# A change to a kernel

A Trainium2 kernel in raw Bass. Each change is traced through the code before it is run; then its result is given, and at the end why.

## The inputs

From the reference program:

~~~python
D_MODEL = 1024
BATCH = 1
SEQ = 1024
DEPTH = 1
DEC_BATCH = 8
DEC_SEQ = 1
PAST_LEN = 1024
PAGE_SIZE = 128
HEAD_DIM = 64
H_FOX = 6
H_SB = 6
FOX_W = H_FOX * HEAD_DIM
SB_W = H_SB * HEAD_DIM
D_LRU = D_MODEL - FOX_W - SB_W
LRU_BLOCKS = 4
LRU_BW = D_LRU // LRU_BLOCKS
LRU_C = 8.0
LRU_CONV = 4
D_FF = 2816
FFN_CONV = 3
Q_BLOCK = 128
DN_ALPHA = (2 * DEPTH) ** 0.25
DN_BETA = (8 * DEPTH) ** -0.25
LN_EPS = 1e-5
FGATE_BIAS = 3.0
IN_SIZES = (FOX_W, FOX_W, FOX_W, H_FOX, SB_W, SB_W, SB_W, D_LRU, D_LRU)
IN_SCALES = (1.0, 1.0, DN_BETA, 1.0, 1.0, 1.0, DN_BETA, 1.0, 1.0)
IN_SPLITS = tuple(int(v) for v in np.cumsum(IN_SIZES)[:-1])
kernel_name = "hybrid_fox_sb_rglru_step"
~~~

The reference program's inputs, by name, type and shape:

~~~text
x_prompt: float32 [1, 1024, 1024]
x_sample: float32 [8, 1, 1024]
cache_fox_k: float32 [1, 80, 128, 6, 64]
cache_fox_v: float32 [1, 80, 128, 6, 64]
cache_fox_logf: float32 [1, 80, 128, 6]
cache_sb_k: float32 [1, 80, 128, 6, 64]
cache_sb_v: float32 [1, 80, 128, 6, 64]
state_lru_h: float32 [1, 8, 256]
state_lru_conv: float32 [1, 8, 3, 256]
state_ffn_conv: float32 [1, 8, 2, 2816]
page_table: int32 [8, 8]
c_prompt: float32 [1, 1024]
c_sample: float32 [8, 1024]
w_ada: float32 [1, 1024, 6144]
b_ada: float32 [1, 6144]
w_in: float32 [1, 1024, 2822]
b_fgate: float32 [1, 6]
w_lru_conv: float32 [1, 4, 256]
b_lru_conv: float32 [1, 256]
w_rgate: float32 [1, 4, 64, 64]
b_rgate: float32 [1, 256]
w_igate: float32 [1, 4, 64, 64]
b_igate: float32 [1, 256]
lru_lambda: float32 [1, 256]
w_out: float32 [1, 1024, 1024]
ln1_g: float32 [1, 1024]
ln1_b: float32 [1, 1024]
w_up: float32 [1, 1024, 5632]
w_ffn_conv: float32 [1, 3, 2816]
b_ffn_conv: float32 [1, 2816]
w_down: float32 [1, 2816, 1024]
ln2_g: float32 [1, 1024]
ln2_b: float32 [1, 1024]
~~~

## The kernel

This version passes the check below. Parts that the changes do not touch are left out, as marked.

~~~python
import concourse.bass as bass
from concourse import mybir
from concourse.alu_op_type import AluOpType as ALU
from contextlib import ExitStack
F32 = mybir.dt.float32
F32R = mybir.dt.float32r
I32 = mybir.dt.int32
ACT = mybir.ActivationFunctionType
AX = mybir.AxisListType
ds = bass.ds
P = 128
def hybrid_step(nc, i, o):
    SEQ, D = i["x_prompt"].shape[1:]
    NB = i["x_sample"].shape[0]
    TOK = SEQ + NB
    NCH = 3
    CH = TOK // NCH
    KT = D // P
    TT = SEQ // P
    HD = i["cache_fox_k"].shape[4]
    H = i["cache_fox_k"].shape[3]
    W = H * HD
    WT = W // P
    DL = i["state_lru_h"].shape[2]
    LT = DL // P
    DFF = i["w_down"].shape[1]
    FT = DFF // P
    NPG = i["page_table"].shape[1]
    NPOOL = i["cache_fox_k"].shape[1]
    NC = NB + 1
    FQ, FK, FV, FG = 0, W, 2 * W, 3 * W
    SQ = FG + H
    SK, SV, XR = SQ + W, SQ + 2 * W, SQ + 3 * W
    XG = XR + DL
# ... lines 35 to 37 left out
    with ExitStack() as ctx:
        def sb(name, shape, dt=F32):
            return ctx.enter_context(nc.sbuf_tensor(name, shape, dt))
        def sem(name):
            return ctx.enter_context(nc.semaphore(name))
        def sems(name, n):
            return [sem(f"{name}{k}") for k in range(n)]
        qk_scr = nc.dram_tensor("qk_scr", [2, 2 * W, SEQ], F32).ap()
        f_scr = nc.dram_tensor("f_scr", [4, H, SEQ], F32).ap()
        sq_scr = nc.dram_tensor("sq_scr", [NB, 2 * W], F32).ap()
        psA = ctx.enter_context(nc.psum_tensor("psA", [P, 3, 512], F32))
        psB = ctx.enter_context(nc.psum_tensor("psB", [P, 3, 512], F32))
        psT = ctx.enter_context(nc.psum_tensor("psT", [P, 2, 512], F32))
        proj_ps = (psA, psB)
        ident = sb("ident", [P, P])
        acts_hi = sb("acts_hi", [P, KT, TOK], F32R)
        acts_lo = sb("acts_lo", [P, KT, TOK], F32R)
        modT = sb("modT", [P, 6 * KT, NC])
        NVA = 6 * KT + 4 * LT + 4 * LT + 2 * KT
        NVB = 4 * FT
        NVC = NB * 3 * LT + NB * LT
        NVD = NB * 2 * FT
# ... lines 60 to 64 left out
        misc = sb("misc", [P, TOK])
# ... lines 66 to 70 left out
        def sbA(name, shape, dt=F32):
            return stA.enter_context(nc.sbuf_tensor(name, shape, dt))
# ... lines 73 to 85 left out
        A_ADA = 0
        A_WLC = 6 * KT
        A_BLC = A_WLC + 4 * LT
        A_BR = A_BLC + LT
        A_BI = A_BR + LT
        A_LAM = A_BI + LT
        A_L1G = A_LAM + LT
        A_L1B = A_L1G + KT
        A_WFC = NVA
        A_BFC = NVA + 3 * FT
        A_SLC = NVA + NVB
        A_SLH = A_SLC + NB * 3 * LT
        A_SFC = NVA + NVB + NVC
        st = ExitStack()
        def sb1(name, shape, dt=F32):
            return st.enter_context(nc.sbuf_tensor(name, shape, dt))
# ... lines 102 to 111 left out
        def sb2(name, shape, dt=F32):
            return st2.enter_context(nc.sbuf_tensor(name, shape, dt))
# ... lines 114 to 118 left out
        def sb3(name, shape, dt=F32):
            return st3.enter_context(nc.sbuf_tensor(name, shape, dt))
# ... lines 121 to 128 left out
        def sb4(name, shape, dt=F32):
            return st4.enter_context(nc.sbuf_tensor(name, shape, dt))
        k_st = sb4("k_st", [P, 2, SEQ], F32R)
        v_raw = sb4("v_raw", [P, 2, TT, HD])
        v_st = sb4("v_st", [P, 2, TT, 2 * HD], F32R)
        o_low = misc[:, 0:512]
        o_sum = misc[:, 512:1024]
        st5 = ExitStack()
        def sb5(name, shape, dt=F32):
            return st5.enter_context(nc.sbuf_tensor(name, shape, dt))
        fq_rows = sb5("fq_rows", [P, 2, SEQ], F32R)
        fk_rows = sb5("fk_rows", [P, 2, SEQ], F32R)
        probs = sb5("probs", [P, 3, SEQ])
        pt_hi = sb5("pt_hi", [P, 2, TT, P], F32R)
        pt_lo = sb5("pt_lo", [P, 2, TT, P], F32R)
        row_max = sb5("row_max", [P, 16])
        row_sum = sb5("row_sum", [P, 16])
        row_inv = sb5("row_inv", [P, 16])
        st5.close()
        st6 = ExitStack()
        def sb6(name, shape, dt=F32):
            return st6.enter_context(nc.sbuf_tensor(name, shape, dt))
# ... lines 151 to 159 left out
        def sb7(name, shape, dt=F32):
            return st7.enter_context(nc.sbuf_tensor(name, shape, dt))
# ... lines 162 to 194 left out
        def sb8(name, shape, dt=F32):
            return st8.enter_context(nc.sbuf_tensor(name, shape, dt))
# ... lines 197 to 203 left out
        GMAX = 6
        GROUPS = []
# ... lines 206 to 209 left out
        def sb9(name, shape, dt=F32):
            return st9.enter_context(nc.sbuf_tensor(name, shape, dt))
# ... lines 212 to 220 left out
        def sbB(name, shape, dt=F32):
            return stB.enter_context(nc.sbuf_tensor(name, shape, dt))
# ... lines 223 to 327 left out
        f_t = sem("f_t")
        f_h = sem("f_h")
        f_l = sem("f_l")
        f_o = sem("f_o")
        o_c = sem("o_c")
        o_x = sem("o_x")
        o_h = sem("o_h")
        o_l = sem("o_l")
        b_z = sem("b_z")
        b_c = sem("b_c")
        b_m = sem("b_m")
        b_e = sem("b_e")
        b_l = sem("b_l")
# ... lines 341 to 348 left out
        k_raw = w_raw[:, 2:4].rearrange("p a k n -> p a (k n)")
        q_hi = w_hi[:].rearrange("p a k n -> p a (k n)")
        q_lo = w_lo[:].rearrange("p a k n -> p a (k n)")
        F_STEPS = 2 * TT
        F_USES = [(s, b) for s in range(F_STEPS) for b in range(1 if s % TT < 4 else 2)]
        F_N = len(F_USES)
        def f_cum(s):
            return sum(1 for x, _ in F_USES if x <= s)
        B_ONE = [(c, kb, max(0, kb * P - 512 * c)) for c in range(2) for kb in range(4 * c + 3, -1, -1)]
        B_STEPS = [(par,) + x for x in B_ONE for par in range(2)]
        B_N = len(B_STEPS)
        B_LAST = [max(k for k, x in enumerate(B_STEPS) if x[0] == g % 2 and x[1] == g // 2) for g in range(4)]
        assert B_N % 4 == 0 and TT == 8
        SCALE = HD ** -0.5
        BIG = 40.0
        LN_EXP = "natural_log_exp_and_others"
        R_CONV = 7 * LT + 1
        R_LOGA = R_CONV + 4 + LT
        R_ONE = R_LOGA + 3
        R_COLS = R_ONE + 2 + LT + 2 + 1
        R_ROWS = R_COLS + 4
        D_SELF, D_MAX, D_MIN = 4, 8, 10
        D_FOX, D_SB, D_P = D_MIN + 3, D_MIN + 6, D_MIN + 7
        D_ACC = D_P + 1
        D_LAST = D_ACC + 4
        def y_bank(tt):
            return (psT[:, 0:2], psB[:, 1:3])[tt % 2]
        V_BANKS = [psA[:, 0], psA[:, 1], psA[:, 2], psB[:, 0], psB[:, 1], psB[:, 2], psT[:, 0], psT[:, 1]]
        def z_bank(k):
            return (psA[:, 0], psB[:, 0], psT[:, 0])[k % 3]
        block = ctx.enter_context(nc.Block())
        FG_N = 6 * WT
        ADA1 = 2 * KT * P // 512
        ADA2 = 4 * KT * P // 512
        ADA_IN = ADA2 - 2 * WT
        NSMALL = 16
        pools = (i["cache_fox_k"][0].rearrange("n t h d -> n t (h d)"),
                 i["cache_sb_k"][0].rearrange("n t h d -> n t (h d)"))
        ALPHA = 2.0 ** 0.25
        EPS = 1e-5
        NF = [sum(GROUPS[:k]) for k in range(len(GROUPS) + 1)]
# ... lines 390 to 399 left out
        def v_pages(engine, b, kind):
            for p in range(NPG):
                page = engine.value_load(table[0:1, ds(b * NPG + p, 1)], min_val=0, max_val=NPOOL - 1)
                engine.wait_ge(d_v, 2 * NPG * b + NPG * kind + p + 1)
                engine.dma_start(v_page[:, kind, p], vpools[kind][ds(page, 1)].rearrange("a t w -> (a t) w")).then_inc(s_vl[NPG * kind + p], 16)
        @block.sync
        def _(sp):
            small = 0
            def load(dst, src):
                nonlocal small
                small += 16
                sp.dma_start(dst, src).then_inc(s_small, 16)
# ... lines 412 to 437 left out
            def ada_load(n, slot):
                sp.wait_ge(s_amm, n - 1)
                sp.dma_start(w_ada1[:, slot], w_ada[:, :, ds(n * 512, 512)]).then_inc(s_al[slot], 16)
            def w_load(n, slot, col):
                sp.wait_ge(s_wlo, n + 1)
                sp.dma_start(w_raw[:, slot], w_in[:, :, ds(col, P)]).then_inc(s_wl[slot], 16)
# ... lines 444 to 449 left out
            def pages(u, b, kind):
                sp.wait_ge(s_km, 8 * u + 8)
                sp.dma_start(q_row[:, kind], sq_scr[ds(b, 1), kind * W:kind * W + W].to_broadcast([P, W])).then_inc(s_ql[kind], 16)
                for p in range(NPG):
                    page = sp.value_load(table[0:1, ds(b * NPG + p, 1)], min_val=0, max_val=NPOOL - 1)
                    sp.wait_ge(s_kfree, 8 * u + p + 1)
                    if kind == 0:
                        sp.dma_start(lf_pages[:, p, ds(b, 1), :].rearrange("p a h -> p (a h)"),
                                     i["cache_fox_logf"][0][ds(page, 1)].rearrange("a t h -> (a t) h")).then_inc(s_lf, 16)
                    sp.dma_start(k_page[:, p], pools[kind][ds(page, 1)].rearrange("a t w -> (a t) w")).then_inc(s_kl[p], 16)
            def q_tile(t, columns):
                for j in range(2):
                    w_load(2 * t + j + 2, j, columns[j])
                    ada_load(ADA1 + ADA_IN + 2 * t + j, j)
# ... lines 464 to 468 left out
            def kv_tile(t, columns):
                for j in range(4):
                    if columns[j] is None:
                        sp.wait_ge(s_wlo, FG_N + 1)
                        sp.dma_start(w_raw[:, 0, :, 0:H], w_in[:, :, FG:FG + H]).then_inc(s_wl[0], 16)
                    else:
                        w_load(2 * WT + 4 * t + j + 2, j % 2, columns[j])
                    if j == 0:
                        sp.wait_ge(s_sq, 16)
                    pages(4 * t + j, 2 * t + j // 2, j % 2)
# ... lines 479 to 494 left out
            def qkv_load(fox, t, par):
                hd = 2 * t + par
                row = hd * HD + (0 if fox else W)
                for half in range(2):
                    sp.dma_start(q_raw[half * HD:half * HD + HD, par], qk_scr[0, ds(row, HD)]).then_inc(s_hl[par], 16)
                    sp.dma_start(k_raw[half * HD:half * HD + HD, par], qk_scr[1, ds(row, HD)]).then_inc(s_hl[par], 16)
                v = o["p_fox_v" if fox else "p_sb_v"][0, 0].rearrange("(t p) h d -> p t h d", p=P)
                sp.dma_start(v_raw[:, par], v[:, :, ds(hd, 1)].rearrange("p t a d -> p t (a d)")).then_inc(s_hl[par], 16)
            def f_load(t, par):
                hd = 2 * t + par
                sp.dma_start(fq_rows[0:2, par].bitcast(F32), f_scr[0:2, ds(hd, 1)].rearrange("n a s -> n (a s)")).then_inc(s_fl[par], 16)
                sp.dma_start(fk_rows[2:4, par].bitcast(F32), f_scr[2:4, ds(hd, 1)].rearrange("n a s -> n (a s)")).then_inc(s_fl[par], 16)
# ... lines 507 to 539 left out
            def g_load(m, slot, src, nk=KT):
                sp.wait_ge(g_ws, m + 1)
                sp.dma_start(w_raw[:, slot, 0:nk], src).then_inc(g_wl[slot], 16)
# ... lines 543 to 595 left out
        def _(pool):
# ... lines 597 to 612 left out
            def unit(u, kind, round_):
                for p in range(NPG):
                    if p == 0:
                        pool.wait_ge(s_ql[kind], 16 * round_)
                    pool.wait_ge(s_kl[p], 16 * (u + 1))
                    last = nc.gpsimd.tensor_tensor(k_page[:, p], k_page[:, p], q_row[:, kind], ALU.mult)
                    last.then_inc(s_km, 1)
# ... lines 620 to 633 left out
            with pool.Fori(0, WT) as t:
                for x in range(B_N):
                    par, c, kb, q0 = B_STEPS[x]
                    pool.wait_ge(b_h, B_N * t + x + 1)
                    nc.gpsimd.tensor_tensor(w_lo2[:, x % 2, q0:512], z_w[:, x % 4, q0:512], w_hi2[:, x % 2, q0:512].bitcast(F32),
                                            ALU.subtract).then_inc(b_lo, 1)
            with pool.Fori(0, NB) as b:
                v_pages(pool, b, 1)
            for n in range(2 * KT):
                f, cols = n % KT, slice(n // KT * 512, n // KT * 512 + 512)
                pool.wait_ge(n_hi, n + 1)
                nc.gpsimd.tensor_tensor(acts_lo[:, f, cols], h2_full[:, n % 2], acts_hi[:, f, cols].bitcast(F32), ALU.subtract).then_inc(n_lo, 1)
            pool.wait_ge(y_b, 48)
            for tt in range(TT + 1):
# ... lines 648 to 651 left out
        def _(dve):
# ... lines 653 to 664 left out
            dve.wait_ge(s_vte, 3)
            def mod_evict(n, chunk, bank):
                dve.wait_ge(s_atr, n + 1)
                nc.vector.tensor_tensor(modT[:, ds(4 * chunk, 4)], bank.rearrange("p (k c) -> p k c", c=NC),
                                        vecT[:, ds(4 * chunk, 4)].rearrange("p (k c) -> p k c", c=1).to_broadcast([P, 4, NC]),
                                        ALU.add).then_inc(s_aev, 1)
# ... lines 671 to 674 left out
            def split(n, half, round_, cols=P):
                dve.wait_ge(s_wl[half], 16 * round_)
                dve.wait_ge(s_pm, n + 1)
                nc.vector.tensor_copy(w_hi[:, half, :, 0:cols], w_raw[:, half, :, 0:cols]).then_inc(s_whi, 1)
                dve.wait_ge(s_whi, n + 1)
                nc.vector.tensor_tensor(w_lo[:, half, :, 0:cols], w_raw[:, half, :, 0:cols], w_hi[:, half, :, 0:cols].bitcast(F32),
                                        ALU.subtract).then_inc(s_wlo, 1)
            split(0, 0, 1)
            for h in range(2):
                for f in range(KT):
                    n = h * KT + f
                    dve.wait_ge(s_hf, n + 1)
                    nc.vector.tensor_copy(acts_hi[:, f, h * 512:h * 512 + 512], h_full[:, n % 2]).then_inc(s_hhi, 1)
                    dve.wait_ge(s_hhi, n + 1)
                    nc.vector.tensor_tensor(acts_lo[:, f, h * 512:h * 512 + 512], h_full[:, n % 2],
                                            acts_hi[:, f, h * 512:h * 512 + 512].bitcast(F32), ALU.subtract).then_inc(s_hlo, 1)
            dve.wait_ge(s_vt, 3)
            dve.wait_ge(s_one, 1)
# ... lines 693 to 695 left out
            dve.wait_ge(s_hs, 2)
            nc.vector.tensor_copy(acts_hi[:, :, SEQ:TOK], hs_full[:]).then_inc(s_hs, 1)
            dve.wait_ge(s_hs, 3)
            nc.vector.tensor_tensor(acts_lo[:, :, SEQ:TOK], hs_full[:], acts_hi[:, :, SEQ:TOK].bitcast(F32), ALU.subtract).then_inc(s_hs, 1)
            for n in range(ADA1, ADA1 + ADA_IN - 1):
                mod_evict(n, n, psT[:, 1, 0:4 * NC])
            def reduce(u, kind, b):
                for p in range(NPG):
                    dve.wait_ge(s_km, 8 * u + p + 1 + 2 * NPG)
                    nc.vector.tensor_reduce(scores[:, kind, p, ds(b, 1), :].rearrange("p a h -> p (a h)"),
                                            k_page[:, p].rearrange("p (h d) -> p h d", d=HD),
                                            AX.X, ALU.add).then_inc(s_kfree, 1)
# ... lines 708 to 717 left out
            V = nc.vector
            def step(ins):
                ins.then_inc(s_fc, 1)
            def gates_logit():
                dve.wait_ge(s_const, 2)
                V.tensor_copy(ident_r[:], ident[:])
                V.tensor_copy(mask_r[:], mask_f[:]).then_inc(s_cr, 1)
                dve.wait_ge(s_c, 48)
                dve.wait_ge(s_pe, FG_N + 3)
                step(V.tensor_scalar(fg_y[:], fgT, bfg[:, 0:1], -1.0, ALU.add, ALU.mult))
                dve.wait_ge(s_fc, 1)
                step(V.tensor_scalar(fg_e[:], fg_y[:], BIG, None, ALU.min))
            def gates_log():
                dve.wait_ge(s_fa, 2)
                step(V.tensor_tensor(fg_e[:], fg_e[:], fg_y[:], ALU.max))
                dve.wait_ge(s_fc, 3)
                step(V.tensor_scalar(lgT[:], fg_e[:], -1.0, None, ALU.mult))
            def gates_sum():
                dve.wait_ge(s_fc, 4)
                step(V.tensor_tensor_scan(fcum[:], ones[0:H].to_broadcast([H, SEQ]), lgT[:, 0:SEQ], 0.0, ALU.mult, ALU.add))
                dve.wait_ge(s_fc, 5)
                step(V.tensor_copy(fparts[:, 0], fcum[:]))
                dve.wait_ge(s_fc, 6)
                step(V.tensor_tensor(fparts[:, 1], fcum[:], fparts[:, 0].bitcast(F32), ALU.subtract))
                step(V.tensor_scalar(fparts[:, 2], fparts[:, 0].bitcast(F32), -1.0, None, ALU.mult))
                dve.wait_ge(s_fc, 7)
                step(V.tensor_scalar(fparts[:, 3], fparts[:, 1].bitcast(F32), -1.0, None, ALU.mult))
# ... lines 745 to 763 left out
            def build_qk(m, par):
                dve.wait_ge(s_hl[par], 16 * 5 * (m + 1))
                V.tensor_scalar(q_hi[:, par], q_raw[:, par], SCALE, None, ALU.mult)
                V.tensor_copy(k_st[:, par], k_raw[:, par]).then_inc(s_bh[par], 1)
                dve.wait_ge(s_bh[par], 2 * m + 1)
                V.scalar_tensor_tensor(out=q_lo[:, par], in0=q_raw[:, par], scalar=SCALE, in1=q_hi[:, par].bitcast(F32),
                                       op0=ALU.mult, op1=ALU.subtract)
                V.tensor_tensor(k_st[HD:P, par], k_raw[HD:P, par], k_st[HD:P, par].bitcast(F32), ALU.subtract)
            def build_v(m, par):
                V.tensor_copy(v_st[:, par, :, 0:HD], v_raw[:, par]).then_inc(s_bh[par], 1)
                dve.wait_ge(s_bh[par], 2 * m + 2)
                V.tensor_tensor(v_st[:, par, :, HD:2 * HD], v_raw[:, par], v_st[:, par, :, 0:HD].bitcast(F32), ALU.subtract).then_inc(s_b, 1)
            def build(m, par):
                build_qk(m, par)
                build_v(m, par)
            def out_bank(g, n, par, tile, q0, bank):
                r = slice(par * HD, par * HD + HD)
                dve.wait_ge(o_c, n + 1)
                V.tensor_tensor(o_sum[r], bank[0:HD], o_low[r], ALU.add).then_inc(o_x, 1)
                dve.wait_ge(o_x, n + 1)
                V.tensor_copy(acts_hi[r, ds(tile, 1), q0:q0 + 512].rearrange("p a n -> p (a n)"), o_sum[r]).then_inc(o_h, 1)
                dve.wait_ge(o_h, n + 1)
                V.tensor_tensor(acts_lo[r, ds(tile, 1), q0:q0 + 512].rearrange("p a n -> p (a n)"), o_sum[r],
                                acts_hi[r, ds(tile, 1), q0:q0 + 512].rearrange("p a n -> p (a n)").bitcast(F32), ALU.subtract).then_inc(o_l, 1)
            build(0, 0)
            dve.wait_ge(s_fs, 64)
            dve.wait_ge(s_lo_, 32)
            with dve.Fori(0, WT) as t:
                for s in range(F_STEPS + 5):
                    if s < F_STEPS:
                        dve.wait_ge(f_s, F_STEPS * t + s + 1)
                        nk = (s % TT + 1) * P
                        ps = proj_ps[s % 2][:, 0:2].rearrange("p a n -> p (a n)")[:, 0:nk]
                        V.tensor_reduce(row_max[:, s:s + 1], ps, AX.X, ALU.max, negate=True).then_inc(f_m, 1)
                    if 1 <= s < F_STEPS + 1:
                        x = s - 1
                        dve.wait_ge(f_e, F_STEPS * t + x + 1)
                        V.reciprocal(row_inv[:, x:x + 1], row_sum[:, x:x + 1]).then_inc(f_r, 1)
                        dve.wait_ge(f_r, F_STEPS * t + x + 1)
                        nk = (x % TT + 1) * P
                        V.tensor_scalar(probs[:, x % 3, 0:nk], probs[:, x % 3, 0:nk], row_inv[:, x:x + 1], None, ALU.mult).then_inc(f_n, 1)
                    if 2 <= s < F_STEPS + 2:
                        x = s - 2
                        for u, (y, b) in enumerate(F_USES):
                            if y == x:
                                nb = min(4, x % TT + 1 - 4 * b)
                                dve.wait_ge(f_h, F_N * t + u + 1)
                                V.tensor_tensor(pt_lo[:, x % 2, 4 * b:4 * b + nb], psT[:, b, 0:nb * P].rearrange("p (k n) -> p k n", n=P),
                                                pt_hi[:, x % 2, 4 * b:4 * b + nb].bitcast(F32), ALU.subtract).then_inc(f_l, 1)
                    if s >= 7 and (s - 4) % 4 == 3:
                        g = (s - 4) // 4
                        out_bank(g, 4 * t + g, g // 2, t, g % 2 * 512, proj_ps[g % 2][:, 2])
                    if s == 3:
                        dve.wait_ge(f_o, F_STEPS * t)
                        build(t, 1)
                    if s == TT + 3:
                        dve.wait_ge(f_o, F_STEPS * t + TT)
                        build(t + 1, 0)
            def stick_breaking(t, last_one):
                for k in range(B_N + 5):
# ... lines 824 to 830 left out
                    if 2 <= k < B_N + 2:
                        x = k - 2
                        par, c, kb, q0 = B_STEPS[x]
                        dve.wait_ge(b_k, B_N * t + x + 1)
                        dve.wait_ge(b_lo, B_N * t + max(0, x - 3))
                        V.tensor_tensor(z_w[:, x % 4, q0:512], z_s[:, x % 4, q0:512], proj_ps[par][:, 2, q0:512], ALU.subtract).then_inc(b_t, 1)
                    if 4 <= k < B_N + 4:
                        x = k - 4
                        par, c, kb, q0 = B_STEPS[x]
                        dve.wait_ge(b_w, B_N * t + x + 1)
                        dve.wait_ge(b_o, B_N * t + max(0, x - 1))
                        V.tensor_copy(w_hi2[:, x % 2, q0:512], z_w[:, x % 4, q0:512]).then_inc(b_h, 1)
                    if 1 <= k < B_N + 1:
                        x = k - 1
                        par, c, kb, q0 = B_STEPS[x]
                        dve.wait_ge(b_l, B_N * t + x + 1)
                        V.tensor_tensor(z_sp[:, x % 4, q0:512], z_e[:, x % 3, q0:512], z_s[:, x % 4, q0:512], ALU.max).then_inc(b_s, 1)
                    for g in range(4):
                        if k == min(B_LAST[g] + 5, B_N + 4):
                            out_bank(g, 4 * WT + 4 * t + g, g % 2, WT + t, g // 2 * 512, proj_ps[g % 2][:, 1])
                if not last_one:
                    dve.wait_ge(b_o, B_N * t + B_N)
                    for par in range(2):
                        build_v(WT + t + 1, par)
            build(WT, 1)
            with dve.Fori(0, WT - 1) as t:
# ... lines 857 to 861 left out
            def dstep(ins):
                nonlocal dd
                dd += 1
                ins.then_inc(d_d, 1)
                dve.wait_ge(d_d, dd)
# ... lines 867 to 913 left out
            def rstep(ins):
                nonlocal rd
                rd += 1
                ins.then_inc(r_d, 1)
                dve.wait_ge(r_d, rd)
# ... lines 919 to 935 left out
            def v_units(t):
                for i4 in range(NB // 2):
                    for kind in range(2):
                        u = NB * t + 2 * i4 + kind
                        dve.wait_ge(d_v, NPG * (u + 3))
                        dve.wait_ge(d_ac, u + 7)
                        b = NB // 2 * t + i4
                        V.scalar_tensor_tensor(out=d_acc[:, kind], in0=V_BANKS[2 * i4 + kind][0:R48, 0:W], scalar=d_grp[:, b:b + 1],
                                               in1=d_acc[:, kind], op0=ALU.mult, op1=ALU.add).then_inc(d_ac, 1)
# ... lines 945 to 971 left out
            def g_split(m, slot, round_, nk=KT):
                dve.wait_ge(g_wl[slot], 16 * round_)
                dve.wait_ge(g_pm, m + 1)
                V.tensor_copy(w_hi[:, slot, 0:nk], w_raw[:, slot, 0:nk]).then_inc(g_wh, 1)
                dve.wait_ge(g_wh, m + 1)
                V.tensor_tensor(w_lo[:, slot, 0:nk], w_raw[:, slot, 0:nk], w_hi[:, slot, 0:nk].bitcast(F32), ALU.subtract).then_inc(g_ws, 1)
            g_split(0, 0, 1)
            v_units(1)
# ... lines 980 to 991 left out
            def col(ap):
                return ap.rearrange("p a n -> p (a n)")
            with dve.Fori(0, KT // 2) as t:
                for j in range(2):
                    m = 2 * t + j
                    g_split(m + 1, 1 - j, t + 1 + j)
                    dve.wait_ge(m_ev, m + 1)
                    V.tensor_tensor(resT[:, ds(m, 1), SEQ:TOK], proj_ps[j][:, 2:3, CH - NB:CH], modT[:, ds(2 * KT + m, 1), 1:NC], ALU.mult).then_inc(g_ev[j], 1)
            k1 = slice(4 * KT, 5 * KT)
            V.tensor_tensor(ln_f[:, 0], vecT[:, A_L1G:A_L1G + KT], modT[:, k1, 0], ALU.mult)
# ... lines 1002 to 1006 left out
            def norm_rows(n, rows, src, sem_, sq, inc0):
                st = ln_st[0:rows, n % 2]
                for c in range(2):
                    last = V.bn_stats(st[:, 6 * c:6 * c + 6], src[:, 512 * c:512 * c + 512])
                last.then_inc(sem_, 1)
                dve.wait_ge(sem_, inc0 + 1)
                V.bn_aggr(st[:, 12:14], st[:, 0:12]).then_inc(sem_, 1)
                dve.wait_ge(sem_, inc0 + 2)
                V.tensor_scalar(st[:, 14:15], st[:, 13:14], EPS, None, ALU.add).then_inc(sem_, 1)
                dve.wait_ge(sq, n + 1)
                V.reciprocal(st[:, 15:16], st[:, 14:15]).then_inc(sem_, 1)
                dve.wait_ge(sem_, inc0 + 4)
            def halves(h):
                for f in range(KT):
                    n = h * KT + f
                    dve.wait_ge(n_h, n + 1)
                    V.tensor_copy(acts_hi[:, f, h * 512:h * 512 + 512], h2_full[:, n % 2]).then_inc(n_hi, 1)
# ... lines 1024 to 1044 left out
            def over_b(ap):
                return ap.rearrange("p (k a) -> p k a", a=1).to_broadcast([P, KT, NB])
# ... lines 1047 to 1061 left out
            def wc(n, F):
                return vecT[:, ds(A_WFC + n * FT + F, 1)]
            def conv(k, F):
                dve.wait_ge(g_ev[0], KT // 2 * (k + 1) + F + 2)
                V.tensor_scalar(u_c[:], u_a[:], wc(2, F), vecT[:, ds(A_BFC + F, 1)], ALU.mult, ALU.add).then_inc(u_d, 1)
                dve.wait_ge(u_d, 3 * F + 1)
                for n in (1, 0):
                    d = 2 - n
                    V.scalar_tensor_tensor(out=u_c[:, d:SEQ], in0=u_a[:, 0:SEQ - d], scalar=wc(n, F), in1=u_c[:, d:SEQ], op0=ALU.mult, op1=ALU.add)
                    V.scalar_tensor_tensor(out=u_c[:, SEQ:TOK], in0=sfc[:, :, n, ds(F, 1)].rearrange("p b a -> p (b a)"), scalar=wc(n, F),
                                           in1=u_c[:, SEQ:TOK], op0=ALU.mult, op1=ALU.add).then_inc(u_d, 1)
                    if n == 1:
                        dve.wait_ge(u_d, 3 * F + 2)
            def gated(k, f, F):
                dve.wait_ge(u_g_, F + 1)
                dve.wait_ge(g_pm, G_UP0[k] + 2 * f + 4)
                V.tensor_tensor(u_g[:].rearrange("p (c n) -> p c n", c=NCH), u_g[:].rearrange("p (c n) -> p c n", c=NCH),
                                psB[:, :, 0:CH], ALU.mult).then_inc(g_ev[1], 1)
                dve.wait_ge(g_ev[1], KT // 2 * (k + 1) + F + 2)
                V.tensor_copy(g_hi[:, ds(f, 1)], u_g[:].rearrange("p (a n) -> p a n", a=1)).then_inc(u_h, 1)
                dve.wait_ge(u_h, F + 1)
                V.tensor_tensor(g_lo[:, ds(f, 1)], u_g[:].rearrange("p (a n) -> p a n", a=1), g_hi[:, ds(f, 1)].bitcast(F32), ALU.subtract).then_inc(u_l, 1)
            def up(k, f):
                F = NF[k] + f
                round_ = KT // 2 * (k + 1) + F + 1
                g_split(G_UP0[k] + 2 * f + 1, 1, round_)
                if not (isinstance(f, int) and f == 0):
                    gated(k, f - 1, F - 1)
                g_split(G_UP0[k] + 2 * f + 2, 0, round_ + 1)
                conv(k, F)
            def down(k, t, last):
                for j in range(2):
                    m = 2 * t + j
                    M = G_DN0[k] + m
# ... lines 1096 to 1133 left out
            for c in range(2):
                dve.wait_ge(y_f, c + c + 1)
                nf = FT // 2
                bank = (psA, psB)[c]
                V.tensor_copy(ffn_rows[:, c * nf:(c + 1) * nf], bank[0:2 + NB].rearrange("p a n -> p (a n)")[:, 0:nf * P].rearrange("p (f n) -> p f n", n=P)).then_inc(y_f, 1)
        @block.scalar
        def _(act):
            act.wait_ge(s_csil, 1)
            nc.scalar.activation(c_rows, c_half, ACT.Tanh).then_inc(s_ctanh, 1)
            def mod_rows(n, slot, bank):
                act.wait_ge(s_amm, n + 1)
                if not isinstance(n, int) or n >= 2:
                    act.wait_ge(s_atr, n - 1)
                nc.scalar.activation(ada_rows[:, slot], bank[0:NC], ACT.Copy).then_inc(s_arow, 1)
            for n in range(ADA1):
                mod_rows(n, n % 2, psA[:, n % 2])
# ... lines 1150 to 1160 left out
            def evict(n, half, dst, rows=P, samples=False):
                act.wait_ge(s_pm, n + 3)
                if samples:
                    nc.scalar.activation(smpT[:, ds(n, 1), :].rearrange("p a b -> p (a b)"), proj_ps[half][:, NCH - 1, CH - NB:CH], ACT.Copy)
                nc.scalar.activation(dst.rearrange("p (c n) -> p c n", c=NCH), proj_ps[half][0:rows, :, 0:CH], ACT.Copy).then_inc(s_pe, 1)
            with act.Fori(0, WT) as t:
                for j in range(2):
# ... lines 1168 to 1180 left out
            def tok_evict(t, j):
                m = 4 * t + j
                act.wait_ge(s_tt, m + 2)
                act.wait_ge(s_so[j % 2], 16 * (2 * t + j // 2))
                nc.scalar.activation(tok_out[:, j % 2].rearrange("p (a t) n -> p a (t n)", a=2), psT[:], ACT.Copy).then_inc(s_te, 1)
                act.wait_ge(s_te, m + 2)
                act.dma_start(toks[j][:, :, ds(P * t, P)], tok_out[:, j % 2]).then_inc(s_so[j % 2], 16)
            with act.Fori(0, WT) as t:
                for j in range(4):
                    n = 2 * WT + 4 * t + j
                    act.wait_ge(s_st[j % 2], 16 * (WT + t + (1 if j >= 2 else 0)))
                    evict(n, j % 2, tile_out[:, j % 2], samples=True)
                    if j < 2:
# ... lines 1194 to 1211 left out
            for n in range(1, 2 * LT):
                evict(FG_N + 1 + n, (n + 1) % 2, (xrT, xgT)[n % 2][:, n // 2])
            def low_half(n, par, bank):
                act.wait_ge(o_x, n)
                nc.scalar.activation(o_low[par * HD:par * HD + HD], bank[HD:P], ACT.Copy).then_inc(o_c, 1)
            with act.Fori(0, WT) as t:
                for s in range(F_STEPS + 5):
                    if 2 <= s < F_STEPS + 2:
                        x = s - 2
                        act.wait_ge(f_o, F_STEPS * t + max(0, x - 1))
                        for u, (y, b) in enumerate(F_USES):
                            if y == x:
                                nb = min(4, x % TT + 1 - 4 * b)
                                act.wait_ge(f_t, F_N * t + u + 1)
                                nc.scalar.activation(pt_hi[:, x % 2, 4 * b:4 * b + nb], psT[:, b, 0:nb * P].rearrange("p (k n) -> p k n", n=P),
                                                     ACT.Copy).then_inc(f_h, 1)
                    if s < F_STEPS:
                        act.wait_ge(f_m, F_STEPS * t + s + 1)
                        act.wait_ge(f_t, F_N * t + (f_cum(s - 3) if s >= 3 else 0))
                        nk = (s % TT + 1) * P
                        ps = proj_ps[s % 2][:, 0:2].rearrange("p a n -> p (a n)")[:, 0:nk]
                        nc.scalar.activation(probs[:, s % 3, 0:nk], ps, ACT.Exp, bias=row_max[:, s:s + 1],
                                             accum_out=row_sum[:, s:s + 1]).then_inc(f_e, 1)
                    if s >= 7 and (s - 4) % 4 == 3:
                        g = (s - 4) // 4
                        act.wait_ge(f_o, F_STEPS * t + 4 * g + 4)
                        low_half(4 * t + g, g // 2, proj_ps[g % 2][:, 2])
            with act.Fori(0, WT) as t:
                for k in range(B_N + 5):
                    if k < B_N:
                        par, c, kb, q0 = B_STEPS[k]
                        act.wait_ge(b_z, B_N * t + k + 1)
                        act.wait_ge(b_t, B_N * t + max(0, k - 3))
                        nc.scalar.activation(z_s[:, k % 4, q0:512], z_bank(k)[:, q0:512], ACT.Copy).then_inc(b_c, 1)
                    if 1 <= k < B_N + 1:
# ... lines 1247 to 1254 left out
                        par, c, kb, q0 = B_STEPS[x]
                        act.wait_ge(b_t, B_N * t + x + 1)
                        nc.scalar.activation(z_w[:, x % 4, q0:512], z_w[:, x % 4, q0:512], ACT.Exp).then_inc(b_w, 1)
                    for g in range(4):
                        if k == min(B_LAST[g] + 5, B_N + 4):
                            act.wait_ge(b_o, B_N * t + B_LAST[g] + 1)
                            low_half(4 * WT + 4 * t + g, g % 2, proj_ps[g % 2][:, 1])
            A = nc.scalar
            act.wait_ge(d_d, D_MAX)
            act.preload_act_table_set(LN_EXP)
            A.activation(d_f[:], d_f[:], ACT.Exp, bias=d_small[:, 0:1], accum_out=d_small[:, 1:2]).then_inc(d_a, 1)
            act.wait_ge(d_d, D_MIN)
            A.activation(d_e[:], d_e[:], ACT.Exp).then_inc(d_a, 1)
# ... lines 1268 to 1295 left out
            def roots(n, rows, d, q, count):
                act.wait_ge(d, count)
                A.activation(ln_st[0:rows, n % 2, 14:15], ln_st[0:rows, n % 2, 14:15], ACT.Sqrt).then_inc(q, 1)
            act.wait_ge(n_k, 2)
            for tt in range(TT + 1):
                roots(tt, P if tt < TT else NB, n_r, n_q, 6 * tt + 4)
                if tt in (3, TT):
                    h = 0 if tt == 3 else 1
                    for f in range(KT):
# ... lines 1305 to 1308 left out
                        if n >= 2:
                            act.wait_ge(n_lo, n - 1)
                        A.activation(h2_full[:, n % 2], bank, ACT.Identity, bias=ln_f[:, 1, f:f + 1], scale=ln_f[:, 0, f:f + 1]).then_inc(n_h, 1)
            act.wait_ge(n_s, 6)
            for k, gs in enumerate(GROUPS):
                with act.Fori(0, gs) as f:
                    F = NF[k] + f
# ... lines 1316 to 1331 left out
        def _(pe):
# ... lines 1333 to 1348 left out
            def ada(w, dst):
                for k in range(KT):
                    last = nc.tensor.matmul(dst[0:NC], cT[:, k], w[:, k], start=k == 0, stop=k == KT - 1)
                last.then_inc(s_amm, 1)
            def ada_turn(slot, dst):
                for m in range(4):
                    last = nc.tensor.transpose(dst[:, m * NC:(m + 1) * NC], ada_rows[:, slot, m * P:(m + 1) * P], ident[0:NC, 0:NC])
                last.then_inc(s_atr, 1)
# ... lines 1357 to 1390 left out
            def project(n, half, cols=P):
                pe.wait_ge(s_wlo, n + 3)
                pe.wait_ge(s_pe, n + 1)
                for k in range(KT):
                    for w, a in ((w_hi, acts_hi), (w_hi, acts_lo), (w_lo, acts_hi)):
                        for c in range(NCH):
                            last = nc.tensor.matmul(proj_ps[half][0:cols, c, 0:CH], w[:, half, k, 0:cols], a[:, k, c * CH:(c + 1) * CH],
                                                    start=k == 0 and w is w_hi and a is acts_hi, stop=k == KT - 1 and w is w_lo)
                last.then_inc(s_pm, 1)
# ... lines 1400 to 1418 left out
            def to_tokens(t, j):
                pe.wait_ge(s_pe, 2 * WT + 4 * t + j + 3)
                pe.wait_ge(s_te, 4 * t + j + 1)
                for q in range(TT):
                    last = nc.tensor.transpose(psT[:, q // 4, q % 4 * P:q % 4 * P + P], tile_out[:, j % 2, q * P:(q + 1) * P], ident[:])
                last.then_inc(s_tt, 1)
# ... lines 1425 to 1446 left out
            with pe.Fori(0, WT) as t:
                for s in range(F_STEPS + 3):
                    if s < F_STEPS:
                        par, qb = s // TT, s % TT
                        if qb == 0:
                            pe.wait_ge(s_b, 2 * t + par + 3)
                            pe.wait_ge(s_fl[par], 32 * (t + 1))
                        pe.wait_ge(f_e, F_STEPS * t + max(0, s - 1))
                        rows = slice(qb * P, qb * P + P)
                        for c in range(qb // 4 + 1):
# ... lines 1457 to 1465 left out
                    if 2 <= s < F_STEPS + 2:
                        x = s - 2
                        pe.wait_ge(f_n, F_STEPS * t + x + 1)
                        for u, (y, b) in enumerate(F_USES):
                            if y == x:
                                before = [v for v in range(u) if F_USES[v][1] == b]
                                pe.wait_ge(f_l, F_N * t + (before[-1] + 1 if before else 0))
                                for kb in range(4 * b, min(4 * b + 4, x % TT + 1)):
                                    last = nc.tensor.transpose(psT[:, b, kb % 4 * P:kb % 4 * P + P], probs[:, x % 3, kb * P:kb * P + P], ident[:])
                                last.then_inc(f_t, 1)
                    if s >= 3:
                        x = s - 3
                        par, qb = x // TT, x % TT
                        pe.wait_ge(f_l, F_N * t + f_cum(x))
                        if qb % 4 == 0:
                            pe.wait_ge(o_x, 4 * t + max(0, x // 4 - 1))
                        for kb in range(qb + 1):
                            for part in (pt_hi, pt_lo):
                                last = nc.tensor.matmul(proj_ps[x // 4 % 2][:, 2, qb % 4 * P:qb % 4 * P + P], v_st[:, par, kb], part[:, x % 2, kb],
                                                        start=kb == 0 and part is pt_hi, stop=kb == qb and part is pt_lo)
                        last.then_inc(f_o, 1)
            with pe.Fori(0, WT) as t:
                pe.wait_ge(s_b, H + 2 * t + 4)
                for k in range(-1, B_N + 5):
                    if k + 1 < B_N:
                        x = k + 1
                        par, c, kb, q0 = B_STEPS[x]
                        pe.wait_ge(b_c, B_N * t + max(0, x - 2))
                        qs = slice(512 * c + q0, 512 * c + 512)
                        bank = z_bank(x)[:, q0:512]
# ... lines 1496 to 1513 left out
                                         skip_group_check=True).then_inc(b_k, 1)
                    if k >= 5:
                        x = k - 5
                        par, c, kb, q0 = B_STEPS[x]
                        pe.wait_ge(b_lo, B_N * t + x + 1)
                        if kb == 4 * c + 3:
                            pe.wait_ge(o_x, 4 * WT + 4 * t + (0 if c == 0 else par + 1))
                        nc.tensor.matmul(proj_ps[par][:, 1, q0:512], v_st[:, par, kb], w_hi2[:, x % 2, q0:512], start=kb == 4 * c + 3, stop=False,
                                         skip_group_check=True)
                        nc.tensor.matmul(proj_ps[par][:, 1, q0:512], v_st[:, par, kb], w_lo2[:, x % 2, q0:512], start=False, stop=kb == 0,
                                         skip_group_check=True).then_inc(b_o, 1)
            pe.wait_ge(o_x, 4 * 2 * WT)
            pe.sem_inc(d_v, 2 * NPG)
            pe.wait_ge(s_kfree, NPG + 2 * NB * NPG)
            pe.wait_ge(s_lf, 16 * NB * NPG)
            for p in range(NPG):
                dst = slice(p % 4 * P, p % 4 * P + P)
                nc.tensor.transpose(psA[0:R48, p // 4, dst], scores[:, 0, p].rearrange("p b h -> p (b h)"), ident[:])
# ... lines 1532 to 1548 left out
            def v_products(t):
                for i4 in range(NB // 2):
                    for kind in range(2):
                        if (t, 2 * i4 + kind) == (0, 7):
                            pe.wait_ge(d_d, D_ACC)
                        for p in range(NPG):
                            pe.wait_ge(s_vl[NPG * kind + p], 16 * (NB // 2 * t + i4 + 1))
                            nc.tensor.matmul(V_BANKS[2 * i4 + kind][0:R48, 0:W], d_p[:, kind, p], v_page[:, kind, p],
                                             start=p == 0, stop=p == NPG - 1).then_inc(d_v, 1)
# ... lines 1558 to 1577 left out
            pe.wait_ge(r_d, R_COLS)
            for t in range(LT):
                last = nc.tensor.transpose(psA[0:4 + 2 * NB, 0, t * P:(t + 1) * P], lru_cols[:, t], ident[:])
            last.then_inc(r_p, 1)
            pe.wait_ge(r_d, R_ROWS)
            pe.wait_ge(d_d, D_LAST)
            pe.wait_ge(o_l, 4 * 2 * WT)
            def g_project(m, half, round_, hi, lo, nk=KT, gated_=None):
                pe.wait_ge(g_ws, m + 3)
                pe.wait_ge(g_ev[half], round_)
                for k in range(nk):
                    if k == nk - 1 and gated_ is not None:
                        pe.wait_ge(u_l, gated_)
                    for w, a in ((w_hi, hi), (w_hi, lo), (w_lo, hi)):
                        for c in range(NCH):
                            last = nc.tensor.matmul(proj_ps[half][:, c, 0:CH], w[:, half, k], a[:, k, c * CH:(c + 1) * CH],
                                                    start=k == 0 and w is w_hi and a is hi, stop=k == nk - 1 and w is w_lo)
                last.then_inc(g_pm, 1)
# ... lines 1596 to 1602 left out
            def to_rows(tt, dst, src):
                cols = slice(tt * P, tt * P + P) if tt < TT else slice(SEQ, TOK)
                for f in range(KT):
                    last = nc.tensor.transpose(dst[0:cols.stop - cols.start, f // 4, f % 4 * P:f % 4 * P + P], src[:, f, cols], ident[:])
                return last
# ... lines 1608 to 1652 left out
_INS = ["x_prompt", "x_sample", "cache_fox_k", "cache_fox_v", "cache_fox_logf", "cache_sb_k", "cache_sb_v",
# ... lines 1654 to 1656 left out
def _out_shapes(a):
    d, b, s = a["w_in"].shape[0], a["x_prompt"].shape[0], a["x_prompt"].shape[1]
    nb = a["x_sample"].shape[0]
    h, hd = a["cache_fox_k"].shape[3:]
    dl, ff = a["state_lru_h"].shape[2], a["w_down"].shape[1]
    out = [("y_prompt", a["x_prompt"].shape), ("y_sample", a["x_sample"].shape)]
    for pre, n, t in (("p", b, s), ("s", nb, 1)):
        out += [(pre + "_fox_k", (d, n, t, h, hd)), (pre + "_fox_v", (d, n, t, h, hd)), (pre + "_fox_logf", (d, n, t, h)),
                (pre + "_sb_k", (d, n, t, h, hd)), (pre + "_sb_v", (d, n, t, h, hd)), (pre + "_lru_h", (d, n, dl)),
                (pre + "_lru_conv", (d, n, a["state_lru_conv"].shape[2], dl)), (pre + "_ffn_conv", (d, n, a["state_ffn_conv"].shape[2], ff))]
    return out
def kernel(**inputs):
# ... lines 1669 to 1673 left out
    ins = {n: nc.dram_tensor(f"in_{n}", arrays[f"in_{n}"].shape, mybir.dt.from_np(arrays[f"in_{n}"].dtype), kind="ExternalInput").ap()
           for n in _INS}
    shapes = _out_shapes({n: arrays[f"in_{n}"] for n in _INS})
    outs = {n: nc.dram_tensor(f"out_{n}", list(s), F32, kind="ExternalOutput").ap() for n, s in shapes}
# ... lines 1678 to 1681 left out
~~~

## The check

Each version is built for the chip and then run in the instruction-level simulator with its race detector on. The run must end, and the outputs must be finite and agree with the reference within bounds. A version can fail by a data race, a semaphore race, a deadlock, NaN or inf, wrong values, a read of memory that it has not written, or a refusal by the build. The simulator fills memory that was never written with NaN and refuses most reads of bytes that still belong to an earlier tile.

## Change 1, to the kernel above

~~~diff
--- before.py
+++ after.py
@@ -139,8 +139,7 @@
         fq_rows = sb5("fq_rows", [P, 2, SEQ], F32R)
         fk_rows = sb5("fk_rows", [P, 2, SEQ], F32R)
         probs = sb5("probs", [P, 3, SEQ])
-        pt_hi = sb5("pt_hi", [P, 2, TT, P], F32R)
-        pt_lo = sb5("pt_lo", [P, 2, TT, P], F32R)
+        pt = sb5("pt", [P, 2, TT, 2, P], F32R)
         row_max = sb5("row_max", [P, 16])
         row_sum = sb5("row_sum", [P, 16])
         row_inv = sb5("row_inv", [P, 16])
@@ -331,6 +330,7 @@
         f_o = sem("f_o")
         o_c = sem("o_c")
         o_x = sem("o_x")
+        o_y = sem("o_y")
         o_h = sem("o_h")
         o_l = sem("o_l")
         b_z = sem("b_z")
@@ -352,6 +352,7 @@
         F_STEPS = 2 * TT
         F_USES = [(s, b) for s in range(F_STEPS) for b in range(1 if s % TT < 4 else 2)]
         F_N = len(F_USES)
+        F_BANKS = F_STEPS // 2
         def f_cum(s):
             return sum(1 for x, _ in F_USES if x <= s)
         B_ONE = [(c, kb, max(0, kb * P - 512 * c)) for c in range(2) for kb in range(4 * c + 3, -1, -1)]
@@ -776,7 +777,20 @@
             def build(m, par):
                 build_qk(m, par)
                 build_v(m, par)
-            def out_bank(g, n, par, tile, q0, bank):
+            def fox_bank(n, par, tile, q0, bank):
+                r = slice(par * HD, par * HD + HD)
+                dve.wait_ge(o_c, n + 1)
+                V.tensor_tensor(o_sum[r], bank[0:HD], o_low[r], ALU.add).then_inc(o_x, 1)
+                dve.wait_ge(o_x, n + 1)
+                parts = o_sum[r].rearrange("p (q e n) -> p q e n", q=2, e=2)
+                V.tensor_tensor(parts[:, :, 0], parts[:, :, 0], parts[:, :, 1], ALU.add).then_inc(o_y, 1)
+                dve.wait_ge(o_y, n + 1)
+                hi = acts_hi[r, ds(tile, 1), q0:q0 + 2 * P].rearrange("p a (q n) -> p (a q) n", q=2)
+                lo = acts_lo[r, ds(tile, 1), q0:q0 + 2 * P].rearrange("p a (q n) -> p (a q) n", q=2)
+                V.tensor_copy(hi, parts[:, :, 0]).then_inc(o_h, 1)
+                dve.wait_ge(o_h, n + 1)
+                V.tensor_tensor(lo, parts[:, :, 0], hi.bitcast(F32), ALU.subtract).then_inc(o_l, 1)
+            def out_bank(n, par, tile, q0, bank):
                 r = slice(par * HD, par * HD + HD)
                 dve.wait_ge(o_c, n + 1)
                 V.tensor_tensor(o_sum[r], bank[0:HD], o_low[r], ALU.add).then_inc(o_x, 1)
@@ -808,11 +822,11 @@
                             if y == x:
                                 nb = min(4, x % TT + 1 - 4 * b)
                                 dve.wait_ge(f_h, F_N * t + u + 1)
-                                V.tensor_tensor(pt_lo[:, x % 2, 4 * b:4 * b + nb], psT[:, b, 0:nb * P].rearrange("p (k n) -> p k n", n=P),
-                                                pt_hi[:, x % 2, 4 * b:4 * b + nb].bitcast(F32), ALU.subtract).then_inc(f_l, 1)
-                    if s >= 7 and (s - 4) % 4 == 3:
-                        g = (s - 4) // 4
-                        out_bank(g, 4 * t + g, g // 2, t, g % 2 * 512, proj_ps[g % 2][:, 2])
+                                V.tensor_tensor(pt[:, x % 2, 4 * b:4 * b + nb, 1], psT[:, b, 0:nb * P].rearrange("p (k n) -> p k n", n=P),
+                                                pt[:, x % 2, 4 * b:4 * b + nb, 0].bitcast(F32), ALU.subtract).then_inc(f_l, 1)
+                    if s >= 5 and s % 2 == 1:
+                        g = (s - 5) // 2
+                        fox_bank(F_BANKS * t + g, g // (TT // 2), t, g % (TT // 2) * 2 * P, proj_ps[g % 2][:, 2])
                     if s == 3:
                         dve.wait_ge(f_o, F_STEPS * t)
                         build(t, 1)
@@ -847,7 +861,7 @@
                         V.tensor_tensor(z_sp[:, x % 4, q0:512], z_e[:, x % 3, q0:512], z_s[:, x % 4, q0:512], ALU.max).then_inc(b_s, 1)
                     for g in range(4):
                         if k == min(B_LAST[g] + 5, B_N + 4):
-                            out_bank(g, 4 * WT + 4 * t + g, g % 2, WT + t, g // 2 * 512, proj_ps[g % 2][:, 1])
+                            out_bank(F_BANKS * WT + 4 * t + g, g % 2, WT + t, g // 2 * 512, proj_ps[g % 2][:, 1])
                 if not last_one:
                     dve.wait_ge(b_o, B_N * t + B_N)
                     for par in range(2):
@@ -1223,7 +1237,7 @@
                             if y == x:
                                 nb = min(4, x % TT + 1 - 4 * b)
                                 act.wait_ge(f_t, F_N * t + u + 1)
-                                nc.scalar.activation(pt_hi[:, x % 2, 4 * b:4 * b + nb], psT[:, b, 0:nb * P].rearrange("p (k n) -> p k n", n=P),
+                                nc.scalar.activation(pt[:, x % 2, 4 * b:4 * b + nb, 0], psT[:, b, 0:nb * P].rearrange("p (k n) -> p k n", n=P),
                                                      ACT.Copy).then_inc(f_h, 1)
                     if s < F_STEPS:
                         act.wait_ge(f_m, F_STEPS * t + s + 1)
@@ -1232,10 +1246,10 @@
                         ps = proj_ps[s % 2][:, 0:2].rearrange("p a n -> p (a n)")[:, 0:nk]
                         nc.scalar.activation(probs[:, s % 3, 0:nk], ps, ACT.Exp, bias=row_max[:, s:s + 1],
                                              accum_out=row_sum[:, s:s + 1]).then_inc(f_e, 1)
-                    if s >= 7 and (s - 4) % 4 == 3:
-                        g = (s - 4) // 4
-                        act.wait_ge(f_o, F_STEPS * t + 4 * g + 4)
-                        low_half(4 * t + g, g // 2, proj_ps[g % 2][:, 2])
+                    if s >= 5 and s % 2 == 1:
+                        g = (s - 5) // 2
+                        act.wait_ge(f_o, F_STEPS * t + 2 * g + 2)
+                        low_half(F_BANKS * t + g, g // (TT // 2), proj_ps[g % 2][:, 2])
             with act.Fori(0, WT) as t:
                 for k in range(B_N + 5):
                     if k < B_N:
@@ -1258,7 +1272,7 @@
                     for g in range(4):
                         if k == min(B_LAST[g] + 5, B_N + 4):
                             act.wait_ge(b_o, B_N * t + B_LAST[g] + 1)
-                            low_half(4 * WT + 4 * t + g, g % 2, proj_ps[g % 2][:, 1])
+                            low_half(F_BANKS * WT + 4 * t + g, g % 2, proj_ps[g % 2][:, 1])
             A = nc.scalar
             act.wait_ge(d_d, D_MAX)
             act.preload_act_table_set(LN_EXP)
@@ -1477,12 +1491,11 @@
                         x = s - 3
                         par, qb = x // TT, x % TT
                         pe.wait_ge(f_l, F_N * t + f_cum(x))
-                        if qb % 4 == 0:
-                            pe.wait_ge(o_x, 4 * t + max(0, x // 4 - 1))
+                        if qb % 2 == 0:
+                            pe.wait_ge(o_x, F_BANKS * t + max(0, x // 2 - 1))
                         for kb in range(qb + 1):
-                            for part in (pt_hi, pt_lo):
-                                last = nc.tensor.matmul(proj_ps[x // 4 % 2][:, 2, qb % 4 * P:qb % 4 * P + P], v_st[:, par, kb], part[:, x % 2, kb],
-                                                        start=kb == 0 and part is pt_hi, stop=kb == qb and part is pt_lo)
+                            last = nc.tensor.matmul(proj_ps[x // 2 % 2][:, 2, qb % 2 * 2 * P:(qb % 2 + 1) * 2 * P], v_st[:, par, kb],
+                                                    pt[:, x % 2, kb].rearrange("p e n -> p (e n)"), start=kb == 0, stop=kb == qb)
                         last.then_inc(f_o, 1)
             with pe.Fori(0, WT) as t:
                 pe.wait_ge(s_b, H + 2 * t + 4)
@@ -1517,12 +1530,12 @@
                         par, c, kb, q0 = B_STEPS[x]
                         pe.wait_ge(b_lo, B_N * t + x + 1)
                         if kb == 4 * c + 3:
-                            pe.wait_ge(o_x, 4 * WT + 4 * t + (0 if c == 0 else par + 1))
+                            pe.wait_ge(o_x, F_BANKS * WT + 4 * t + (0 if c == 0 else par + 1))
                         nc.tensor.matmul(proj_ps[par][:, 1, q0:512], v_st[:, par, kb], w_hi2[:, x % 2, q0:512], start=kb == 4 * c + 3, stop=False,
                                          skip_group_check=True)
                         nc.tensor.matmul(proj_ps[par][:, 1, q0:512], v_st[:, par, kb], w_lo2[:, x % 2, q0:512], start=False, stop=kb == 0,
                                          skip_group_check=True).then_inc(b_o, 1)
-            pe.wait_ge(o_x, 4 * 2 * WT)
+            pe.wait_ge(o_x, (F_BANKS + 4) * WT)
             pe.sem_inc(d_v, 2 * NPG)
             pe.wait_ge(s_kfree, NPG + 2 * NB * NPG)
             pe.wait_ge(s_lf, 16 * NB * NPG)
@@ -1581,7 +1594,7 @@
             last.then_inc(r_p, 1)
             pe.wait_ge(r_d, R_ROWS)
             pe.wait_ge(d_d, D_LAST)
-            pe.wait_ge(o_l, 4 * 2 * WT)
+            pe.wait_ge(o_l, (F_BANKS + 4) * WT)
             def g_project(m, half, round_, hi, lo, nk=KT, gated_=None):
                 pe.wait_ge(g_ws, m + 3)
                 pe.wait_ge(g_ev[half], round_)
~~~

### Trace

**Step 1. The diff, hunk by hunk.**
- `pt_hi` and `pt_lo` merge into `pt` [P, 2, TT, 2, P] F32R.
- A new semaphore `o_y` is added.
- `F_BANKS` = 16 // 2 = 8.
- `fox_bank` is new: two adds on `o_sum`, then 256 columns into `acts_hi`/`acts_lo`, using `o_c`, `o_x`, `o_y`, `o_h`, `o_l`. `out_bank` loses `g`.
- The DVE subtract uses `pt[..., 1]` and `pt[..., 0]`; `fox_bank` runs at odd s ≥ 5.
- The DVE stick-breaking base goes from `4 * WT` to `F_BANKS * WT`.
- The ACT copy writes `pt[..., 0]`.
- ACT `low_half` runs at odd s ≥ 5 behind `f_o ≥ 16t + 2g + 2`.
- The ACT stick-breaking base becomes `F_BANKS * WT`.
- PE issues one 256-column matmul per `kb` into `proj_ps[x // 2 % 2][:, 2]`, with an `o_x` wait at even `qb`.
- The PE stick-breaking base becomes `F_BANKS * WT`, and the final `o_x` and `o_l` waits become `(F_BANKS + 4) * WT`.

**Step 2. Space, operands, semaphore count.** W = 384, WT = 3, TT = 8. `pt` takes 2·8·2·128·4 = 16384 bytes per partition, equal to the two 8192-byte tensors it replaces. One semaphore is added; the declarations are partly left out, so no total can be formed. The matmul output is 256 fp32 columns at offset 0 or 256, inside one 512-column bank. `pt[:, x % 2, kb]` is [P, 2, P], contiguous, so `p (e n)` merges. The ACT and DVE outputs step 256 elements between blocks inside the partition. The second add in `fox_bank` has both SBUF inputs starting at `par * HD`, the same quadrant. In `hi`, `ds(tile, 1)` has size 1 and merges with `q`; the shape [64, 2, 128] equals that of `parts[:, :, 0]`.

**Step 3. Arithmetic.** `v_st[:, par, kb]` holds V hi in columns 0:64 and V lo in 64:128, so PSUM partitions 0:64 get V hi products and 64:128 get V lo products. Columns are (q, e, n): even `qb` at 0:256, odd `qb` at 256:512, with e = 0 from `pt` hi and e = 1 from `pt` lo. The first add folds partitions, the second folds e. All four products are summed, as before. Group g holds x = 2g and 2g + 1; `par` = g // 4; `q0` = (g % 4)·256. For g = 5: x = 10, 11, `par` 1, `qb` 2, 3, `q0` 256, tokens 256:512. These agree.

**Step 4. Do the two groups in one bank disturb each other's written-bits?** The Trainium skill, PSUM — Partial Sum Buffer, states that `first_mm` clears bits over the bank but leaves data. The even group has stopped at `kb == qb` before the odd group starts, and the same page states that matmuls complete in program order. Nothing adds to the even columns afterwards, so they keep their sums.

**Step 5. Counts.** s runs 0..20; odd s from 5 to 19 give g = 0..7, eight per trip on ACT and DVE. After three trips `o_c`, `o_x`, `o_y`, `o_h`, `o_l` stand at 24 = `F_BANKS * WT`. Stick-breaking adds 4·3 = 12, total 36 = (8 + 4)·3, which both final waits name. `o_y` waits n + 1 with n = 0..23 and is incremented only in `fox_bank`.

**Step 6. Bank reuse on PE.** At x = 4, t = 0, PE writes `psA` bank 2 again and waits `o_x ≥ 1`: group 0's first add is done, and it waited on `o_c`, so ACT's read is done too. At x = 14: `o_x ≥ 6` covers g = 5, the previous user of `psB`. At t = 1, x = 0: `o_x ≥ 8`; x = 2 waits 8 as well, covering g = 7. ACT reads group g after `f_o ≥ 16t + 2g + 2`, both groups complete, and DVE reads after `o_c ≥ n + 1`. Bank access is ordered PE, ACT, DVE, PE.

**Step 7. Deadlock?** Group 0: PE issues x = 1 at its s = 4, needing `f_l` from DVE s = 3. ACT at s = 5 first waits `f_o ≥ 2` (x = 3), the same value `low_half` needs. PE at s = 7 (x = 4) needs `o_x ≥ 1` from DVE s = 5; that step needs `f_s ≥ 6`, `f_e ≥ 5`, `f_h` for x = 3 (PE transposes at s = 5) and `o_c ≥ 1` from ACT s = 5. All come from PE steps up to 5. At g = 7, s = 19, `f_o ≥ 16` arrives from PE s = 18. No cycle.

**Step 8. `pt` slots.** ACT writes e = 0 after `f_o ≥ x − 1`, so the matmuls of x − 2 have finished reading the slot. DVE writes e = 1 after `f_h`, inheriting that order; PE reads after `f_l ≥ f_cum(x)`. Blocks 0..`qb` are written in both halves before the read.

**Step 9. `o_low`.** `low_half(n)` waits `o_x ≥ n`, so the add of n − 1 has read `o_low`. Unchanged in form.

**Step 10. `o_sum` inside and between calls.** Inside a call each dependent instruction has a wait: `o_x`, `o_y`, `o_h`. Question: the first add of call n + 1 overwrites `o_sum[r]`, which the last subtract of call n reads; is that ordered? No wait on `o_l` exists there. In the old schedule fox calls g = 0 and 1 shared `par` 0, and other DVE instructions with self-waits (`f_r`) lay between. Now g = 0 at s = 5 and g = 1 at s = 7: at s = 6 the reciprocal increments `f_r` and DVE waits for it, a later DVE instruction seen complete. The last pair is tighter: g = 6 at s = 17, g = 7 at s = 19, both `par` 1. At s = 18 DVE issues nothing (x = 17 and x = 16 are out of range), and at s = 19 only `fox_bank`. The subtract of g = 6 is directly followed by the overwriting add of g = 7.

**Step 11. Does the wait `o_c ≥ n + 1` carry the order?** ACT's `low_half(7)` waits `o_x ≥ 7` (first add of g = 6 only) and `f_o ≥ 16`. PE's x = 15 waited `f_l ≥ 24`, incremented at DVE s = 17 before `fox_bank(6)`, and `o_x ≥ 6`. None of these follows the in-place add, copy or subtract of g = 6. The in-place write and the copy are closed by the `o_y` and `o_h` self-waits. The subtract's read of `o_sum[64:128]` against the next add's write has no semaphore. For g = 5 → 6 (s = 15, 17) the `f_r` wait at s = 16 lies between. In the old code the last pair, s = 15 and 19, also had s = 16 between; the adjacency is new in the fox loop.

**Step 12. Is a same-engine write after read hazardous?** The Trainium skill, VectorE: DVE Perf Modes, warns that read-after-write between consecutive DVE instructions needs a semaphore; on write after read the Trainium skill does not say. In the printed stick-breaking loop, `B_LAST` = 6, 7, 22, 23 gives k = 11, 12, 27, 28 with alternating `par`, so no same-rows adjacency occurs there. The old code therefore offers no printed precedent at this spot. The start of stick-breaking is partly left out.

**Step 13. Weighing.** Arithmetic, counts, banks and progress close. One access pair stays unordered by any semaphore on every trip: the `o_l` subtract of g = 6 reading `o_sum[64:128]`, and the first add of g = 7 writing it, back to back on DVE. The kernel otherwise guards its same-engine pairs with waits, and no line closes this one. It is first met at t = 0, s = 19. The forecast is a data race on `o_sum`, with a pass as the alternative if the in-order DVE queue is accepted as ordering a write after a read.

Verdict before the run: it fails with a data race (chance of passing: 45 in 100).

### Result

The version failed with a data race.

~~~text
RaceCondition: Single-core race (core 0)
WRITE(misc) without proper synchronization with prior op READ(misc) which is DVE instruction #360, but this WRITE is only synchronized with DVE instructions through #359.
Prior Instruction I-4468 : DVE TensorTensor out=[dt.float32r@acts_lo_set:R[DVE_tmp_4469][[8256, 64], [1, 256]]] in=[dt.float32@misc_set+66560:[[1032, 64], [256, 2], [1, 128]], dt.float32@acts_hi_set:R[DVE_tmp_4465][[8256, 64], [1, 256]]] op=AluOpType.subtract  update:S[o_l]++1
Current Instruction I-4474 : DVE TensorTensor wait:S[o_c]>=R[DVE_tmp_4471] out=[dt.float32@misc_set+66560:[[1032, 64], [1, 512]]] in=[dt.float32@psB_set+1024:[[1536, 64], [1, 512]], dt.float32@misc_set+66048:[[1032, 64], [1, 512]]] op=AluOpType.add  update:S[o_x]++1
~~~

## Trying a fix

Steps 10 to 13 found it: the READ(misc), #360, is the `o_l` subtract of `fox_bank` g = 6; I-4474, waiting on `o_c`, is the add of g = 7, synchronized only through #359. A repair needs `o_l` at n before that add; alternating rows spare `out_bank`.

~~~diff
--- before.py
+++ after.py
@@ -779,4 +779,5 @@
                 build_v(m, par)
             def fox_bank(n, par, tile, q0, bank):
+                dve.wait_ge(o_l, n)
                 r = slice(par * HD, par * HD + HD)
                 dve.wait_ge(o_c, n + 1)
~~~

Before call n exactly n calls have incremented `o_l`, on DVE itself, so the wait counts the preceding subtract and closes the overwrite without a cycle. At n = 0 it passes at once, and the total stays 36. The banks, `pt` slots and later `misc` uses traced clean. The remaining risks are a fault behind this first message and one more register-valued wait per call. Chance of passing: 88 in 100.

The patched version passed the check.

The pass confirms that waiting for `o_l` to reach n orders the previous subtract before the next first add; the patched version was not run on a chip. It cures the fault the check found and keeps the whole change. The other fox calls already had DVE self-waits between them, so the wait gives up only the back-to-back issue of g = 6 and g = 7. One sentence of the try went too far: the trace followed the banks, the `pt` slots and `o_low`, but no later use of `misc`. Other than `o_sum` and `o_low` in the stick-breaking loop, any such use lies in lines left out or goes by a name declared there, so only the pass speaks for it.

## Why change 1 failed

The rule comes from the message: a DVE write needs a wait or an explicit drain that covers an earlier DVE read of the same bytes. Before the change, the last same-row calls in the fox loop sat at s = 15 and 19, and `dve.wait_ge(f_r, ...)` at s = 16 covered the earlier subtract.

Harm on a chip is unsettled: the measurement in the Trainium skill, VectorE: DVE Perf Modes, is of a same-engine read after write, and this pair is a write after a read.

The trace in hindsight. Steps 10 and 11 decided it, and they hold on the empty s = 18 and the missing wait on `o_l`. One detail of step 11 needs care: the wait `o_x ≥ 6` is issued at x = 14, where `qb` is even, and x = 15 only inherits it through PE's queue; the conclusion stands. The result settles the doubt of steps 12 and 13 for the checker only: DVE queue order is not accepted for a write after a read.

The patched version's pass supports steps 3, 5, 6 and 7. Step 2 (semaphore total) and step 12 (start of stick-breaking) met left-out lines and left them open. Step 7 rested on the left-out `f_s` increment.

To carry over. When a change makes a helper run more often in a software-pipelined loop, walk the tail steps where the other stages have dropped out. Check that some wait orders the helper's first write to its scratch after its own last read from the previous call. The wait may count that read itself or a later compute instruction of the same engine, as the `f_r` wait does.
